# A change to a kernel

A Trainium2 kernel in raw Bass. Each change is traced through the code before it is run; then its result is given, and at the end why.

## The inputs

From the reference program:

~~~python
D_MODEL = 1024
BATCH = 1
SEQ = 1024
DEPTH = 1
DEC_BATCH = 8
DEC_SEQ = 1
PAST_LEN = 2048
PAGE_SIZE = 128
HEAD_DIM = 64
ROT_DIM = HEAD_DIM // 4
ROPE_THETA = 500000.0
A_HEADS = 8
A_KV_HEADS = 2
A_GROUP = A_HEADS // A_KV_HEADS
IDX_HEADS = 8
IDX_DIM = 32
IDX_ROT_DIM = IDX_DIM // 4
TOPK_MAX = 256
B_WINDOWS = (128, 512, 2048)
B_DILATIONS = (1, 4, 16)
B_GROUPS = 3
B_HPG = 4
B_HEADS = B_GROUPS * B_HPG
QBLK = 128
MOE_GROUPS = 4
EXPERTS_PER_GROUP = 4
N_EXPERTS = MOE_GROUPS * EXPERTS_PER_GROUP
TOP_IN_GROUP = 2
D_EXPERT = 256
ALPHA = (2.0 * DEPTH) ** 0.25
BETA = (8.0 * DEPTH) ** -0.25
LN_EPS = 1e-5
A_WIDTH = A_HEADS * HEAD_DIM
B_OUT_WIDTH = B_HPG * HEAD_DIM
IN_SIZES = (A_HEADS * HEAD_DIM, A_KV_HEADS * HEAD_DIM, A_KV_HEADS * HEAD_DIM,
            IDX_HEADS * IDX_DIM, IDX_DIM, IDX_HEADS,
            B_HEADS * HEAD_DIM, B_HEADS * HEAD_DIM, B_HEADS * HEAD_DIM,
            D_MODEL, D_MODEL)
IN_WIDTH = sum(IN_SIZES)
~~~

The reference program's inputs, by name, type and shape:

~~~text
x_prompt: float32 [1, 1024, 1024]
x_sample: float32 [8, 1, 1024]
cache_k: float32 [1, 160, 128, 2, 64]
cache_v: float32 [1, 160, 128, 2, 64]
cache_idx_k: float32 [1, 160, 128, 32]
state_win1: float32 [1, 8, 128, 2, 4, 64]
state_win2: float32 [1, 8, 512, 2, 4, 64]
state_win3: float32 [1, 8, 2048, 2, 4, 64]
page_table: int32 [8, 16]
c_prompt: float32 [1, 1024]
c_sample: float32 [8, 1024]
w_ada: float32 [1, 1024, 6144]
b_ada: float32 [1, 6144]
w_in: float32 [1, 1024, 5416]
w_up_a: float32 [1, 512, 1024]
w_up_b: float32 [1, 256, 1024]
w_o: float32 [1, 1024, 1024]
ln1_g: float32 [1, 1024]
ln1_b: float32 [1, 1024]
ln2_g: float32 [1, 1024]
ln2_b: float32 [1, 1024]
w_rg: float32 [1, 1024, 4]
b_rg: float32 [1, 4]
w_re: float32 [1, 1024, 16]
b_re: float32 [1, 16]
w1: float32 [1, 16, 1024, 256]
w3: float32 [1, 16, 1024, 256]
w2: float32 [1, 16, 256, 1024]
~~~

## The kernel

This version passes the check below. Parts that the changes do not touch are left out, as marked.

~~~python
import numpy as np
import concourse.bass as bass
from concourse import mybir
F32 = mybir.dt.float32
F32R = mybir.dt.float32r
BF16 = mybir.dt.bfloat16
I32 = mybir.dt.int32
ACT = mybir.ActivationFunctionType
ALU = mybir.AluOpType
AX = mybir.AxisListType
P = 128
D = 1024
KD = D // P
T = 1024
NT = T // P
NS = 8
# ... lines 17 to 36 left out
CA = 2 * AW + 40
# ... lines 38 to 43 left out
class Chain:
# ... lines 45 to 57 left out
    def leave(self, turns):
        assert self.n - self.start == self.steps, (self.n - self.start, self.steps)
        self.at, self.n = 0, self.start + turns * self.steps
class Arena:
    def __init__(self, nc):
        self.offsets = {}
        self.nc, self.off, self.end = nc, (nc.sbuf_base + 63) // 64 * 64, nc.sbuf_usable_end
    def __call__(self, name, shape, dt=F32):
        size = {F32: 4, F32R: 4, I32: 4, BF16: 2}[dt] * int(np.prod(shape[1:]))
        h = self.nc.alloc_sbuf_tensor_at(name, shape, dt, offset=self.off)
        self.offsets[name] = self.off
        self.off = (self.off + size + 63) // 64 * 64
        assert self.off <= self.end, (name, self.off - self.end)
        return h
    def rest(self, name, shape):
        return self.nc.alloc_sbuf_tensor_at(name + "_rest", shape, F32R, offset=self.offsets[name])
# ... lines 74 to 84 left out
def split(chain, vec, x, high, rest):
    chain.link(vec.tensor_copy(high, x))
    return vec.tensor_tensor(rest, x, high.bitcast(F32), ALU.subtract)
# ... lines 88 to 91 left out
def declare(nc, ins, outs):
# ... lines 93 to 100 left out
    k.sb = Arena(nc)
    sb = k.sb
# ... lines 103 to 124 left out
    k.mod_f = sb("mod_f", [P, 2 * KD, NS + 1])
# ... lines 126 to 135 left out
def place_sparse(k):
    sb = k.sb
# ... lines 138 to 143 left out
    k.xt_a = [sb(f"xt{u}", [P, KD, P]) for u in range(2)]
    k.ht_a = [sb(f"ht{u}", [P, KD, P]) for u in range(2)]
    sb.off = loads
# ... lines 147 to 156 left out
    k.w_b_hi0 = k.nc.alloc_sbuf_tensor_at("w_b_high_first", [P, KD, CB], F32R, offset=sb.offsets["w_b1"])
    k.w_b_hi = k.nc.alloc_sbuf_tensor_at("w_b_high_next", [P, KD, CB], F32R, offset=sb.offsets["w_b0"])
    k.w_b_lo = [sb.rest(f"w_b{g}", [P, KD, CB]) for g in range(BG)]
    k.iq_t = sb("iq_t", [P, 2, T])
    k.ik_t = sb("ik_t", [P, T])
# ... lines 162 to 166 left out
    here, sb.off = sb.off, k.hs_at
    k.hs = sb("hs_t", [P, KD, NS])
    sb.off = here
# ... lines 170 to 180 left out
def stage_modulation(k):
    nc, sb, ins = k.nc, k.sb, k.ins
    sb.off = k.mark_w_b
# ... lines 184 to 190 left out
    assert sb.off <= k.mark_index
# ... lines 192 to 201 left out
    with nc.Block(no_gpsimd_drain=True) as block:
# ... lines 203 to 215 left out
        def _(act):
# ... lines 217 to 220 left out
            for c in range(NCH):
# ... lines 222 to 224 left out
                nc.scalar.copy(quarters[c % 2][:], bank(k, c % 2)).then_inc(quarters_taken, 1)
# ... lines 226 to 249 left out
        def _(dve):
# ... lines 251 to 254 left out
            for c in range(NCH):
                dve.wait_ge(sum_done, c + 1)
                out = bank(k, 2 + c % 2)
                for j in range(4):
                    f = 4 * c + j
                    ins_ = dve.tensor_scalar(k.mod_f[:, f, :], out[:, j * 9:j * 9 + 9], bias_f[:, f:f + 1],
                                             1.0 if f >= KD else 0.0, ALU.add, ALU.add)
                ins_.then_inc(evac_done, 1)
    sb.off = k.after_w_a
# ... lines 264 to 271 left out
def stage_project_sparse(k):
    nc, sb, ins, outs = k.nc, k.sb, k.ins, k.outs
    xt, ht, w_a = k.xt_a, k.ht_a, k.w_a
    here, sb.off = sb.off, sb.offsets["w_b1"]
    w_hi = sb("w_a_high", [P, KD, CA], F32R)
    ht_hi = [sb(f"ht_high{u}", [P, KD, P], F32R) for u in range(2)]
    assert sb.off <= k.mark_b
    sb.off = here
    w_lo, ht_lo = sb.rest("w_a", [P, KD, CA]), [sb.rest(f"ht{u}", [P, KD, P]) for u in range(2)]
# ... lines 281 to 285 left out
    assert sb.off <= k.pages_at
    k.pages = nc.alloc_sbuf_tensor_at("page_list", [1, NS * NPG], I32, offset=k.pages_at)
    here, sb.off = sb.off, sb.offsets["w_b0"]
    k.kt_early = [sb(f"keys_t{h}", [P, NS, 256]) for h in range(EARLY_HALVES)]
    assert sb.off <= sb.offsets["w_b1"]
    sb.off = here
    k.early_at = sb.off
    pieces = [nc.alloc_sbuf_tensor_at("index_keys_t0", [P, 4, 512], F32, offset=sb.offsets["s_a"]), sb("index_keys_t1", [P, 2, 512]),
              nc.alloc_sbuf_tensor_at("index_keys_t2", [P, 2, 512], F32, offset=k.spare_at)]
    k.ikt_first = pieces[0]
    k.ikt = {b: pieces[p][:, i, :] for b, (p, i) in {0: (0, 0), 4: (0, 1), 1: (0, 2), 2: (0, 3), 3: (1, 0), 5: (1, 1), 6: (2, 0), 7: (2, 1)}.items()}
    ik_rows = sb("index_key_rows", [P, NS, 4], I32)
    ik_page, ik_part = sb("index_key_page", [P, NS, 4], I32), sb("index_key_part", [P, 1], I32)
    assert sb.off <= k.pages_at, (sb.off, k.pages_at)
    S = k.semaphore
# ... lines 301 to 303 left out
    h_raw, h_high, h_ready = S("ha_raw"), S("ha_high"), S("ha_ready")
# ... lines 305 to 314 left out
    with nc.Block(no_gpsimd_drain=True) as block:
        @block.sync
        def _(sp):
# ... lines 318 to 323 left out
            for n in range(NT):
                u = n % 2
                if n + 2 < NT:
                    sp.wait_ge(h_raw, n + 1)
                    sp.dma_start(xt[u][:].rearrange("p k t -> p (k t)"), ins["x_tiles"][n + 2]).then_inc(x_loaded[u], 16)
# ... lines 329 to 343 left out
        def _(pe):
            def products(n):
# ... lines 346 to 349 left out
                for chunks in (((0, 512), (512, 512)), ((1024, 40),)):
                    if len(chunks) == 1 and n == SAMPLES_AFTER + 1:
                        pe.wait_ge(ps_taken, 1)
                    for kk in range(KD):
                        if n == 0:
                            pe.wait_ge(w_rest, kk + 1)
                        for c, w in chunks:
                            out = bank(k, 3 * u + c // 512)
                            last = matmul_split(nc, out[:, 0:w], ht_hi[u][:, kk, :], ht_lo[u][:, kk, :], w_hi[:, kk, c:c + w],
# ... lines 359 to 392 left out
        def _(act):
            def high_part(n):
                act.wait_ge(h_raw, n + 1)
                nc.scalar.copy(ht_hi[n % 2][:], ht[n % 2][:]).then_inc(h_high, 1)
            def take_queries(n):
                act.wait_ge(trans_done, n + 1)
                nc.scalar.copy(k.q_t[:, :, n * P:(n + 1) * P], bank(k, 6).rearrange("p (g c) -> p g c", g=4)).then_inc(q_taken, 1)
            for kk in range(KD):
# ... lines 401 to 403 left out
                nc.scalar.copy(w_hi[:, kk, :], w_a[:, kk, :]).then_inc(w_high, 1)
            high_part(1)
            for n in range(NT):
# ... lines 407 to 413 left out
                nc.scalar.copy(pa[u][:, 512:1024], bank(k, 3 * u + 1))
                nc.scalar.copy(pa[u][:, 1024:1056], bank(k, 3 * u + 2)[:, 0:32])
# ... lines 416 to 422 left out
        def _(dve):
            ch = Chain(dve, dve_chain)
            sh, sc = k.mod_f[:, 0:KD, NS:NS + 1], k.mod_f[:, KD:2 * KD, NS:NS + 1]
            def modulate(n):
# ... lines 427 to 430 left out
                for kk in range(KD):
                    last = dve.tensor_scalar(ht[u][:, kk, :], xt[u][:, kk, :], sc[:, kk, :], sh[:, kk, :], ALU.mult, ALU.add)
                last.then_inc(h_raw, 1)
            def take_keys(n):
# ... lines 435 to 438 left out
                ch.do(dve.tensor_copy(k.iq_t[:, :, cols], src[:, P:3 * P].rearrange("p (g c) -> p g c", g=2)))
                dve.tensor_copy(k.ik_t[:, cols], src[:, 3 * P:4 * P]).then_inc(k_taken, 1)
# ... lines 441 to 446 left out
            def take_samples():
# ... lines 448 to 458 left out
                dve.sem_inc(ps_taken, 1)
# ... lines 460 to 463 left out
            for kk in range(KD):
                dve.wait_ge(w_high, kk + 1)
                dve.tensor_tensor(w_lo[:, kk, :], w_a[:, kk, :], w_hi[:, kk, :].bitcast(F32), ALU.subtract).then_inc(w_rest, 1)
            modulate(1)
            dve.wait_ge(k.const_sem, 2 * 16)
            ch.link(dve.tensor_tensor(k.hs[:], k.xs_t[:], k.mod_f[:, KD:2 * KD, 0:NS], ALU.mult))
            dve.tensor_tensor(k.hs[:], k.hs[:], k.mod_f[:, 0:KD, 0:NS], ALU.add).then_inc(hs_ready, 1)
# ... lines 471 to 483 left out
        def _(pool):
            def rest_part(n):
                pool.wait_ge(h_high, n + 1)
                pool.tensor_tensor(ht_lo[n % 2][:], ht[n % 2][:], ht_hi[n % 2][:].bitcast(F32), ALU.subtract).then_inc(h_ready, 1)
# ... lines 488 to 504 left out
    sb.off = k.mark_index
def stage_index_scores(k):
    nc, sb, ins = k.nc, k.sb, k.ins
    retire(k)
    here, sb.off = sb.off, sb.offsets["w_b2"]
    kt = k.kt_early + [sb(f"keys_t{h}", [P, NS, 256]) for h in (3, 4, 5)]
    assert sb.off <= k.mark_b
    sb.off = here
    relu = [nc.alloc_sbuf_tensor_at("relu0", [P, 4, T], F32, offset=sb.offsets["w_b1"]), sb("relu1", [P, 4, T])]
    kt.append(nc.alloc_sbuf_tensor_at("keys_t6", [P, NS, 256], F32, offset=sb.offsets["w_b1"] + 16 * T))
    kt.append(sb("keys_t7", [P, NS, 256]))
    k.xb_at = (sb.off + 1023) // 1024 * 1024
    k.xb = [nc.alloc_sbuf_tensor_at(f"xb{u}", [P, KD, P], F32, offset=k.xb_at + 4 * D * u) for u in range(2)]
    iq_rep = nc.alloc_sbuf_tensor_at("iq_rep", [NS, IH, 4, ID], F32, offset=k.xb_at)
    sb.off = k.xb_at + 2 * 4 * D
    iq_d = sb("iq_diag", [P, NS, 4, IH])
    q_z = sb("q_placed", [P, NS, 32])
    own_kt = sb("own_kt", [P, NS])
    emask, wmask = sb("head_mask", [NS, 2, P]), sb("sum_mask", [P, 2, 32])
    spread = sb("weights_spread", [NS, 2, P])
    weight, wsum = sb("head_weight", [P, 2]), sb("sum_weights", [P, 2, 32])
    rows32 = sb("slot_scores", [32, 512])
    own = sb("own_dots", [NS, IH, ID])
    own_sum, own_score = sb("own_sum", [NS, IH]), sb("own_score", [NS, 1])
    kt_rows, kt_page, kt_part = sb("key_rows", [P, 32], I32), sb("key_page", [P, 32], I32), sb("key_part", [P, 1], I32)
    assert sb.off <= k.early_at, (sb.off, k.early_at)
    S = k.semaphore
    dots_done, relu_done, relu_used, added = S("dots_done"), S("relu_done"), S("relu_used"), S("score_added")
# ... lines 533 to 539 stand in the diff
    own_done, own_taken = S("own_scores_done"), S("own_scores_taken")
    keys_done, keys_taken = S("key_scores"), S("key_scores_taken")
    ikd_done, ikd_relu, sum_done, sum_taken = S("index_dots"), S("index_dots_relu"), S("index_sums"), S("index_sums_taken")
    own_score_ready, scores_stored = S("own_score_ready"), S("slot_scores_stored")
    w_high, w_rest_done = S("w_b0_high"), S("w_b0_rest")
    dve_chain = S("dve_chain_i")
    chunks = {t: [(c, min(512, P * (t + 1) - c)) for c in range(0, P * (t + 1), 512)] for t in range(2, NT)}
    items = [(t, g, i) for t in range(2, NT) for g in range(2) for i in range(len(chunks[t]))]
    heads = [(t, g, r) for t in range(2, NT) for g in range(2) for r in range(4)]
    proj = k.proj_s
    def items_of(t):
        return [x for x in items if x[0] == t]
# ... lines 552 to 560 left out
    with nc.Block(no_gpsimd_drain=True) as block:
        @block.sync
        def _(sp):
# ... lines 564 to 579 left out
            for u in range(2):
                sp.dma_start(k.xb[u][:].rearrange("p k t -> p (k t)"), ins["x_tiles"][u]).then_inc(xb_loaded, 16)
            sp.dma_start(k.score_d[:, 0:PAST].rearrange("b (j c) -> b j c", j=4), rows32[:]).then_inc(scores_stored, 16)
            sp.wait_ge(scores_stored, 32)
            sp.wait_ge(xb_loaded, 32)
# ... lines 585 to 597 left out
        def _(pe):
            def place_free(before):
# ... lines 600 to 609 left out
                else:
                    pe.wait_ge(relu_done, items.index(before) + 1)
            def dots(what):
                t, g, i = what
                c, w = chunks[t][i]
                for r in range(4):
                    quarter = slice(32 * r, 32 * r + 32)
                    last = nc.tensor.matmul(psum(what, r)[:, 0:w], k.iq_t[quarter, g, t * P:(t + 1) * P], k.ik_t[quarter, c:c + w],
                                            start=True, stop=True)
                last.then_inc(dots_done, 1)
# ... lines 620 to 641 left out
            def keys(which):
                pe.wait_ge(queries_ready, 1)
                for h in range(4 * which, 4 * which + 4):
                    if h >= EARLY_HALVES:
                        pe.wait_ge(kt_loaded[h], 16 * 16)
                    out = place_of(f"keys{which}")[:, (h % 4) * 256:(h % 4 + 1) * 256]
# ... lines 648 to 677 left out
                    index_keys()
                elif what == "sums":
                    index_sums()
                else:
                    dots(what)
        @block.scalar
        def _(act):
            def rectify(what):
                t, g, i = what
                c, w = chunks[t][i]
                act.wait_ge(dots_done, items.index(what) + 1)
                if i == 0 and t >= 3:
# ... lines 690 to 695 stand in the diff
                    nc.scalar.activation(k.ikt_first[:, 0:2, :], place_of(what)[:, 0:1024].rearrange("p (b c) -> p b c", b=2), ACT.Relu)\
# ... lines 697 to 702 stand in the diff
                elif what not in ("queries", "own", "sums"):
                    rectify(what)
            act.wait_ge(w_loaded, 16)
            act.wait_ge(relu_used, heads.index((NT - 1, 0, 3)) + 1)
            for kk in range(KD):
                nc.scalar.copy(k.w_b_hi0[:, kk, :], k.w_b[0][:, kk, :]).then_inc(w_high, 1)
        @block.vector
        def _(dve):
            ch = Chain(dve, dve_chain)
            part = k.page_part[:].broadcast_to([P, NS])
            dve.scalar_tensor_tensor(k.runs[:], k.page_rows[:], float(PARTS), part, ALU.mult, ALU.add).then_inc(runs_ready, 1)
            dve.wait_ge(rows_loaded, 16 * 2)
# ... lines 715 to 728 left out
            def place():
# ... lines 730 to 742 left out
                dve.sem_inc(queries_ready, 1)
            def weigh():
# ... lines 745 to 747 left out
                dve.sem_inc(own_taken, 1)
# ... lines 749 to 754 left out
            for x, (t, g, r) in enumerate(heads):
# ... lines 756 to 758 left out
                dve.wait_ge(relu_done, items.index((t, g, len(chunks[t]) - 1)) + 1)
# ... lines 760 to 762 left out
                else:
                    dve.wait_ge(relu_used, x)
                    dve.scalar_tensor_tensor(acc, relu[g][:, r, 0:width], w, acc, ALU.mult, ALU.add).then_inc(relu_used, 1)
                if h == IH - 1:
                    dve.wait_ge(relu_used, x + 1)
                    dve.tensor_tensor(acc[:, width - P:width], acc[:, width - P:width], k.causal[:], ALU.add)\
                        .then_inc(added, 1)
                if t == 2 and h == 0:
                    prepare()
                if t == 3 and h == 3:
                    place()
                if t == 4 and h == 3:
# ... lines 775 to 780 stand in the diff
                    .then_inc(w_rest_done, 1)
# ... lines 782 to 787 stand in the diff
    nc, sb, ins, outs = k.nc, k.sb, k.ins, k.outs
    prefix = k.thresholds[:, 0:NT - 2]
    xt = k.xb
    ht = [sb(f"hb{u}", [P, KD, P]) for u in range(2)]
    ht_lo = [sb.rest(f"hb{u}", [P, KD, P]) for u in range(2)]
    ht_hi = [sb(f"hb_high{u}", [P, KD, P], F32R) for u in range(2)]
    pb = [sb(f"pb{u}", [P, 512]) for u in range(2)]
    qk_t = [sb(f"qkb_t{r}", [P, 4, P]) for r in range(3)]
    vb = [sb(f"vb{r}", [P, BH, HD]) for r in range(3)]
    probs = [sb("probs_b0", [P, BH, 2 * P])]
    part = [sb(f"part{u}", [P, 264]) for u in range(2)]
    tmp1 = sb("tmpb1", [P, 8, ROT])
    tmp2 = sb("tmpb2", [P, 8, ROT])
    assert sb.off <= k.xb_at
    sb.off = k.xb_at + 2 * 4 * D
# ... lines 803 to 809 left out
    w_hi = {0: k.w_b_hi0, 2: k.w_b_hi, 1: k.w_b_hi}
    w_lo = k.w_b_lo
    S = k.semaphore
    x_loaded = [S("xb_loaded0"), S("xb_loaded1")]
    k_stored = [S("kb_stored0"), S("kb_stored1")]
    v_stored = [S(f"vb_stored{r}") for r in range(3)]
    flash_stored = [S("part_stored0"), S("part_stored1")]
    h_raw, h_high, h_ready = S("hb_raw"), S("hb_high_ready"), S("hb_ready")
    w_reloaded, w_high, w_rest = S("w_b1_reloaded"), S("w_b_high"), S("w_b_rest")
    qk_done, v_done, qk_taken, v_taken = S("qkb_product"), S("vb_product"), S("qkb_taken"), S("vb_taken")
    rotated, trans_done, trans_taken = S("qkb_rotated"), S("qkb_transposed"), S("qkb_t_taken")
    s_done, max_done, exp_done, pt_done = S("sb_done"), S("maxb_done"), S("expb_done"), S("ptb_done")
# ... lines 822 to 830 stand in the diff
    LANE = CB // 4
    VS = PV[:, 256:256 + LANE]
    widths = [P * (t + 1) for t in range(2, NT)]
    tiles = [(g, t) for g in (0, 2, 1) for t in range(NT)]
    N = len(tiles)
    def has_left(n):
        g, t = tiles[n]
        return (g == 0 and t > 0) or (g == 1 and t % 2 == 1)
    def row_of(n):
        return tiles[n][0] * NT + tiles[n][1]
    lefts = [sum(has_left(m) for m in range(n)) for n in range(N + 1)]
    with nc.Block(no_gpsimd_drain=True) as block:
        @block.sync
        def _(sp):
            def load(n):
                sp.dma_start(xt[n % 2][:].rearrange("p k t -> p (k t)"), ins["x_tiles"][row_of(n)]).then_inc(x_loaded[n % 2], 16)
# ... lines 847 to 874 left out
        def _(pe):
            def products(n, out, first, last_col, kk):
                g, u = tiles[n][0], n % 2
                return matmul_split(nc, out, ht_hi[u][:, kk, :], ht_lo[u][:, kk, :], w_hi[g][:, kk, first:last_col],
# ... lines 879 to 932 left out
                        for q in range(4):
                            last = nc.tensor.matmul(VS[32 * q:32 * q + NS, :], k.hs[:, kk, :],
                                                    w[:, kk, q * LANE:(q + 1) * LANE].bitcast(F32),
                                                    start=kk == 0 and m == 0, stop=kk == KD - 1 and m == 1,
                                                    tile_position=(0, 32 * q), skip_group_check=True)
                last.then_inc(samples_done, 1)
            for n in range(N):
                change = n and n % NT == 0
                if change:
                    scores(n - 1)
                    values(n - 2)
                if n:
# ... lines 945 to 952 stand in the diff
                last.then_inc(qk_done, 1)
                if n >= 1 and not change:
                    scores(n - 1)
                if n >= 2 and not change:
                    values(n - 2)
                if n:
                    pe.wait_ge(v_taken, n)
                for kk in range(KD):
                    last = products(n, V[:, 0:256], 512, 768, kk)
                last.then_inc(v_done, 1)
                if n >= 1:
                    transposes_of_probs(n - 1)
# ... lines 965 to 975 left out
        def _(act):
            sh, sc = k.mod_f[:, 0:KD, NS:NS + 1], k.mod_f[:, KD:2 * KD, NS:NS + 1]
            def exps(n):
                w = 2 * P if has_left(n) else P
                act.wait_ge(max_done, n + 1)
                for h in range(BH):
                    at = (h % 2) * 512 + (h // 2) * w
                    last = nc.scalar.activation(probs[n % 2][:, h, 0:w], SC[:, at:at + w], ACT.Exp,
                                                bias=part[n % 2][:, 256 + h:257 + h], accum_out=part[n % 2][:, 260 + h:261 + h])
                last.then_inc(exp_done, 1)
            def take_probs(n):
                act.wait_ge(pt_done, n + 1)
                nc.scalar.copy(probs_t[n % 2][:, 0:4, :], PT[:, 0:512].rearrange("p (m c) -> p m c", c=P)).then_inc(pt_taken_a, 1)
            def modulate(n):
                if n >= 2:
                    act.wait_ge(x_loaded[n % 2], 16 * (n // 2))
                    act.wait_ge(v_done, n - 1)
                for kk in range(KD):
                    last = nc.scalar.activation(ht[n % 2][:, kk, :], xt[n % 2][:, kk, :], ACT.Identity,
                                                bias=sh[:, kk, :], scale=sc[:, kk, :])
                last.then_inc(h_raw, 1)
# ... lines 997 to 1010 stand in the diff
                if n and n % NT == 0:
                    g = tiles[n][0]
                    act.wait_ge(v_done, n)
                    act.wait_ge(w2_loaded if g == 2 else w_reloaded, 16)
                    for kk in range(KD):
                        nc.scalar.copy(w_hi[g][:, kk, :], k.w_b[g][:, kk, :]).then_inc(w_high, 1)
                act.wait_ge(qk_done, n + 1)
                if n >= 2:
                    act.wait_ge(k_stored[n % 2], 16 * (n // 2))
                nc.scalar.mul(pb[n % 2][:, 0:256], QK[:, 0:256], 0.125)
                nc.scalar.copy(pb[n % 2][:, 256:512], QK[:, 256:512]).then_inc(qk_taken, 1)
                if n >= 1:
# ... lines 1023 to 1026 left out
                nc.scalar.copy(vb[n % 3][:].rearrange("p h d -> p (h d)"), V[:, 0:256]).then_inc(v_taken, 1)
# ... lines 1028 to 1036 left out
        def _(pool):
            def rest_part(n):
                pool.wait_ge(h_high, n + 1)
                pool.tensor_tensor(ht_lo[n % 2][:], ht[n % 2][:], ht_hi[n % 2][:].bitcast(F32), ALU.subtract).then_inc(h_ready, 1)
            def copy_window(g, b, first, last):
                n = (WIN[g] - 1) * 512 // 16
                pool.dma_start(outs[f"win{g}_s"][b, first * n:last * n].rearrange("(a c) -> a c", c=n),
                               ins[f"win{g}"][b, 512 + first * n:512 + last * n].rearrange("(a c) -> a c", c=n)).then_inc(k.win_copied, 16)
            rest_part(1)
            for n in range(N):
                pool.wait_ge(rotated, n + 1)
                if n and n + 1 < N:
                    rest_part(n + 1)
                b, c = n // 3, n % 3
                copy_window(2, b, *((0, 6), (6, 11), (11, 16))[c])
                if c:
                    copy_window(2 - c, b, 0, 16)
        @block.vector
# ... lines 1055 to 1067 stand in the diff
            ch.link(dve.memset(bit[:], -1))
            ch.link(dve.tensor_tensor(level[:], prefix, bit[:].broadcast_to([P, NT - 2]), ALU.bitwise_xor))
            def search(turn):
                step, part_no = turn
                for j in (2 * part_no, 2 * part_no + 1):
                    w = widths[j]
                    ch.wait(1)
                    ch.do(dve.tensor_scalar(hits[j % 2][:, 0:w], k.scores[:, k.score_off[j]:k.score_off[j] + w],
                                            level[:, j:j + 1].bitcast(F32), 0.0, ALU.is_ge, ALU.add, accum_out=count[:, j:j + 1]))
                if part_no == 2:
                    ch.wait()
                    ch.link(dve.tensor_scalar(keep[:], count[:], float(TOPK), None, ALU.is_ge))
# ... lines 1080 to 1117 left out
            for n in range(N):
                if n and n % NT == 0:
                    g = tiles[n][0]
                    for kk in range(KD):
                        dve.wait_ge(w_high, (n // NT - 1) * KD + kk + 1)
                        dve.tensor_tensor(w_lo[g][:, kk, :], k.w_b[g][:, kk, :], w_hi[g][:, kk, :].bitcast(F32), ALU.subtract)\
# ... lines 1124 to 1128 left out
                dve.sem_inc(rotated, 1)
# ... lines 1130 to 1145 left out
    sb.off = k.mark_w_b
def stage_attend_prompt(k):
    nc, sb, ins, outs = k.nc, k.sb, k.ins, k.outs
# ... lines 1149 to 1160 left out
    bias = [sb(f"bias{u}", [P, T], BF16) for u in range(2)]
# ... lines 1162 to 1175 left out
    after, sb.off = sb.off, here
    parts = sb("parts", [P, BG, NT, 264])
    assert after <= sb.off
# ... lines 1179 to 1186 left out
    assert sb.off <= k.kw_at, (sb.off, k.kw_at)
    here, sb.off = sb.off, k.kw_at
    k.kw = [sb(f"k_window{g}", [P, NS, 2, P]) for g in range(BG)]
    sb.off = sb.offsets["scores"]
    k.vw = [sb(f"v_window{g}", [P, NS, 256]) for g in range(2)]
    assert sb.off <= k.end_sparse
    sb.off = here
    k.score_at = sb.offsets["above"]
    k.score = nc.alloc_sbuf_tensor_at("score_rows", [P, PAST + 1], F32, offset=k.score_at)
    assert k.score_at + 4 * (PAST + 1) <= sb.offsets["room"]
    S = k.semaphore
# ... lines 1198 to 1222 left out
    with nc.Block(no_gpsimd_drain=True) as block:
# ... lines 1224 to 1286 left out
        def _(pe):
            def scores(m):
# ... lines 1289 to 1295 left out
                for n in range(2):
                    if m:
                        pe.wait_ge(exp_done, 2 * m - 1 + n)
                    if t >= 2:
                        for c, w in chunks:
                            nc.tensor.matmul(SC[n][:, c:c + w], k.big[:], bias[t % 2][:, c:c + w], start=True, stop=False,
# ... lines 1302 to 1312 left out
            def transposes(m, which):
                t, g = pairs[m]
                pe.wait_ge(exp_done, 2 * m + 2)
                for i in which:
# ... lines 1317 to 1376 left out
        def _(act):
            def exps(m):
                t, g = pairs[m]
                width = P * (t + 1)
                for n in range(2):
# ... lines 1382 to 1385 left out
                    nc.scalar.activation(probs[m % 2][:, n, 0:width], SC[n][:, 0:width], ACT.Exp, bias=top[:, t, h:h + 1],
                                         accum_out=den[:, t, h:h + 1]).then_inc(exp_done, 1)
            def take_probs(m, which):
                if m >= 2:
                    act.wait_ge(pv_done, m - 1)
                for i in which:
# ... lines 1392 to 1394 left out
                    nc.scalar.copy(probs_t[m % 2][:, a:b, :], PT[n_group % 2][:, 0:(b - a) * P].rearrange("p (j c) -> p j c", c=P))\
                        .then_inc(pt_taken, 1)
            def take_spread(t):
# ... lines 1398 to 1400 left out
                nc.scalar.copy(spread[:], X.rearrange("p (g c) -> p g c", g=4)).then_inc(spread_taken, 1)
# ... lines 1402 to 1415 left out
        def _(dve):
# ... lines 1417 to 1436 left out
            def make_bias(t, part):
# ... lines 1438 to 1450 left out
                else:
# ... lines 1452 to 1454 left out
                    dve.scalar_tensor_tensor(bias[t % 2][:, 0:width], above[:, 0:width], -1.0, equal[:, 0:width], ALU.add, ALU.add)\
# ... lines 1456 to 1474 left out
            def merge(step):
                if step == 0:
# ... lines 1477 to 1479 left out
                    for g in range(BG):
                        last = dve.tensor_tensor(lift[:, g], low[:], m_of[g], ALU.subtract)
# ... lines 1482 to 1526 left out
            dve.sem_inc(level_final, 1)
# ... lines 1528 to 1536 left out
    sb.off = k.mark_attend
def stage_attend_samples(k):
    nc, sb, ins = k.nc, k.sb, k.ins
# ... lines 1540 to 1542 left out
    here, sb.off = sb.off, k.mark_sparse
# ... lines 1544 to 1547 left out
    assert sb.off <= sb.offsets["scores"]
    sb.off = here
# ... lines 1550 to 1556 left out
    assert sb.off <= k.score_at, (sb.off, k.score_at)
    sb.off = k.score_at
    probs_t = sb("probs_st", [P, RUN, P])
    sb.off = max(sb.off, k.score_at + 4 * W + 63) // 64 * 64
    vp = [sb(f"v_rows{b}", [P, RUN, P]) for b in range(NS)]
    q_z = sb("q_b_placed", [P, BG, 2, NS, 32])
    assert sb.off <= k.kw_at, (sb.off, k.kw_at)
    sb.off = k.kw_at
    probs_bt = sb("probs_sbt", [P, BG, P])
    yb_rows = sb("yb_rows_s", [P, 256])
    S = k.semaphore
# ... lines 1568 to 1582 left out
    with nc.Block(no_gpsimd_drain=True) as block:
# ... lines 1584 to 1661 left out
        def _(act):
            act.wait_ge(high_b_ready, 1)
            nc.scalar.activation(probs_b[:], B[2][:, 0:KB + BG], ACT.Exp, bias=high_b[:], accum_out=total_b[:]).then_inc(expb_done, 1)
            act.wait_ge(pbt_done, 1)
            nc.scalar.copy(probs_bt[:], B[3][:, 0:KB].rearrange("p (g c) -> p g c", g=BG)).then_inc(pbt_taken, 1)
            act.wait_ge(high_ready, 1)
            nc.scalar.activation(sa[:], sa[:], ACT.Exp, bias=high[:], accum_out=total[:]).then_inc(expa_done, 1)
            for n in range(RUN // 4):
                act.wait_ge(pt_done, n + 1)
                nc.scalar.copy(probs_t[:, 4 * n:4 * n + 4, :], PT[n % 2].rearrange("p (j c) -> p j c", c=P)).then_inc(pt_taken, 1)
        @block.vector
        def _(dve):
# ... lines 1674 to 1707 left out
            dve.sem_inc(yb_ready, 1)
# ... lines 1709 to 1723 left out
            dve.sem_inc(ya_ready, 1)
# ... lines 1725 to 1730 left out
    sb.off = k.mark_attend
def stage_mix(k):
    nc, sb, ins = k.nc, k.sb, k.ins
# ... lines 1734 to 1737 left out
    sb.off = k.mark_sparse
# ... lines 1739 to 1741 left out
    assert sb.off <= k.mark_w_b
    sb.off = k.mark_attend
# ... lines 1744 to 1746 left out
    first, second = sb.offsets["w_mix0"], sb.offsets["w_mix_high0"]
    k.w_o_at = [first, first + 8 * D, second, second + 8 * D]
    k.w_o_early = [nc.alloc_sbuf_tensor_at(f"w_o{kk}", [P, D], F32, offset=k.w_o_at[kk // 2 * 2] + 4 * D * (kk % 2)) for kk in range(4)]
    k.w_o_early_rest = [nc.alloc_sbuf_tensor_at(f"w_o{kk}_rest", [P, D], F32R, offset=k.w_o_at[kk // 2 * 2] + 4 * D * (kk % 2))
                        for kk in range(4)]
    slab_hi.append(sb("w_mix_high1", [P, 22, P], F32R))
    h_hi = sb("h_high", [P, KD, T + NS], F32R)
# ... lines 1754 to 1759 left out
    S = k.semaphore
    x_loaded, w_loaded = [S(f"xn_loaded{kk}") for kk in range(KD)], [S("w_mix_loaded0"), S("w_mix_loaded1")]
    high_ready, first_high, w_first = S("mix_high_ready"), S("mix_first_high"), S("w_mix_first_split")
# ... lines 1763 to 1768 left out
    with nc.Block(no_gpsimd_drain=True) as block:
# ... lines 1770 to 1812 left out
        def _(act):
            act.wait_ge(w_loaded[0], 16)
            nc.scalar.copy(slab_hi[0][:, 0:FIRST], slab[0][:, 0:FIRST]).then_inc(first_high, 1)
            for c in range(CH):
                cols, prompt = slice(c * W, (c + 1) * W), slice(c * W, min((c + 1) * W, T))
                for kk in range(KD):
                    if c == 0:
                        act.wait_ge(x_loaded[kk], 16)
                    nc.scalar.activation(h_t[:, kk, prompt], h_t[:, kk, prompt], ACT.Identity, bias=k.mod_f[:, kk, NS:NS + 1],
                                         scale=k.mod_f[:, KD + kk, NS:NS + 1]).then_inc(h_raw, 1)
# ... lines 1823 to 1825 left out
                    nc.scalar.copy(h_hi[:, kk, cols], h_t[:, kk, cols]).then_inc(high_ready, 1)
                nc.scalar.copy(ya_hi[:, :, cols], k.ya_t[:, :, cols]).then_inc(high_ready, 1)
                nc.scalar.copy(yb_hi[:, :, cols], k.yb_t[:, :, cols]).then_inc(high_ready, 1)
# ... lines 1829 to 1835 left out
        def _(dve):
            ch = Chain(dve, S("dve_chain_m"))
            dve.sem_inc(taken, 2)
            ch.link(dve.tensor_tensor(h_t[:, :, T:T + NS], k.xs_t[:], k.mod_f[:, KD:2 * KD, 0:NS], ALU.mult))
            dve.tensor_tensor(h_t[:, :, T:T + NS], h_t[:, :, T:T + NS], k.mod_f[:, 0:KD, 0:NS], ALU.add).then_inc(samples_ready, 1)
# ... lines 1841 to 1848 left out
            dve.wait_ge(first_high, 1)
            dve.tensor_tensor(slab_lo[0][:, 0:FIRST], slab[0][:, 0:FIRST], slab_hi[0][:, 0:FIRST].bitcast(F32), ALU.subtract)\
                .then_inc(w_first, 1)
            for c in range(CH):
                cols = slice(c * W, (c + 1) * W)
                for kk in range(KD):
                    dve.wait_ge(high_ready, c * (KD + 2) + kk + 1)
                    dve.tensor_tensor(h_lo[:, kk, cols], h_t[:, kk, cols], h_hi[:, kk, cols].bitcast(F32), ALU.subtract).then_inc(h_ready, 1)
# ... lines 1857 to 1859 left out
                dve.tensor_tensor(ya_lo[:, :, cols], k.ya_t[:, :, cols], ya_hi[:, :, cols].bitcast(F32), ALU.subtract).then_inc(y_split, 1)
                dve.wait_ge(high_ready, c * (KD + 2) + KD + 2)
                dve.tensor_tensor(yb_lo[:, :, cols], k.yb_t[:, :, cols], yb_hi[:, :, cols].bitcast(F32), ALU.subtract).then_inc(y_split, 1)
# ... lines 1863 to 1884 left out
    sb.off = k.mark_mix
def stage_out(k):
    nc, sb, ins = k.nc, k.sb, k.ins
    N = NT + 1
    EARLY = len(k.w_o_early)
    sb.off = k.mark_sparse
    w_hi = [sb(f"w_o_high{kk}", [P, D], F32R) for kk in range(KD)]
    assert sb.off <= k.w_o_at[0]
    sb.off = k.w_o_at[1]
# ... lines 1894 to 1897 left out
    assert sb.off <= k.w_o_at[2]
    sb.off = k.w_o_at[3]
    k.logits = sb("logits", [P, N, 4 + NE])
    k.eps = sb("eps", [P, 1])
    assert sb.off <= k.mark_w_b
    sb.off = k.mark_w_b
    xr, y, h2 = [[sb(f"{n}_row{u}", [P, D]) for u in range(2)] for n in ("x", "y", "h2")]
    assert sb.off <= k.mark_attend
    sb.off = k.mark_mix
# ... lines 1907 to 1913 left out
    S = k.semaphore
# ... lines 1915 to 1925 left out
    with nc.Block(no_gpsimd_drain=True) as block:
# ... lines 1927 to 1995 left out
        def _(act):
            def high_part(t):
                if t >= 2:
                    act.wait_ge(o_done, t - 1)
                nc.scalar.copy(mix_hi[t % 2][:], k.mix_t[:, :, t * P:(t + 1) * P]).then_inc(mix_high, 1)
            def normalize(t):
                n, u = rows(t), t % 2
                act.wait_ge(var_ready, t + 1)
                nc.scalar.activation(rstd[u][0:n, :], mom[u][0:n, 1:2], ACT.Sqrt, bias=k.eps[0:n, :]).then_inc(root_done, 1)
                act.wait_ge(norm_ready, t + 1)
                nc.scalar.activation(y[u][0:n, :], y[u][0:n, :], ACT.Identity, bias=shift[u][0:n, :], scale=rstd[u][0:n, :])\
                    .then_inc(z_done, 1)
            def take_transposed(t):
# ... lines 2009 to 2012 left out
                nc.scalar.copy(h2_t[:, :, 0:n], TRB.rearrange("p (a c) -> p a c", a=KD)[:, :, 0:n]).then_inc(t_taken, 1)
            high_part(0)
            for kk in range(KD):
                act.wait_ge(wo_loaded[kk], 16)
                nc.scalar.copy(w_hi[kk][:], w_o[kk][:]).then_inc(w_high, 1)
# ... lines 2018 to 2026 left out
        def _(dve):
            ch = Chain(dve, S("dve_chain_o"))
            def rest_part(t):
                dve.wait_ge(mix_high, t + 1)
                dve.tensor_tensor(mix_lo[t % 2][:], k.mix_t[:, :, t * P:(t + 1) * P], mix_hi[t % 2][:].bitcast(F32), ALU.subtract)\
# ... lines 2032 to 2055 left out
            def scale(t):
# ... lines 2057 to 2084 left out
            for kk in range(KD):
                dve.wait_ge(w_high, kk + 1)
                dve.tensor_tensor(w_lo[kk][:], w_o[kk][:], w_hi[kk][:].bitcast(F32), ALU.subtract).then_inc(w_rest, 1)
# ... lines 2088 to 2092 left out
            for t in range(N):
# ... lines 2094 to 2096 left out
                scale(t)
# ... lines 2098 to 2111 left out
    sb.off = k.mark_mix
# ... lines 2113 to 2117 left out
def stage_route(k):
    nc, sb, ins = k.nc, k.sb, k.ins
    A = NT + 1
    sb.off = k.mark_w_b
# ... lines 2122 to 2128 left out
    sb.off = k.mark_sparse
# ... lines 2130 to 2139 left out
    which = sb("which", [P, A])
# ... lines 2141 to 2143 left out
    before = sb("before", [P, A, NE])
# ... lines 2145 to 2153 left out
    assert sb.off <= k.w_o_at[3]
    sb.off = MOE_AT(k)
    k.w_moe = sb("w_moe", [P, MOE_RING * MOE_COLS])
    S = k.semaphore
# ... lines 2158 to 2165 left out
    with nc.Block(no_gpsimd_drain=True) as block:
# ... lines 2167 to 2197 left out
        def _(dve):
            ch = Chain(dve, S("dve_chain_r"))
            dve.wait_ge(first_loaded, 16)
            def one_hot(out, x, best, n):
                ch.link(dve.tensor_tensor(eq[:, :, 0:n], x, over(best, n), ALU.is_equal))
                ch.link(dve.tensor_tensor(eq[:, :, 0:n], eq[:, :, 0:n], first[:, 0:n].unsqueeze(1).broadcast_to([P, A, n]), ALU.mult))
                ch.link(dve.tensor_reduce(which[:], eq[:, :, 0:n], AX.X, ALU.max))
                ch.link(dve.tensor_tensor(out, eq[:, :, 0:n], over(which[:], n), ALU.is_equal))
            gl = k.logits[:, :, 0:4]
            ch.link(dve.tensor_reduce(gmax[:], gl, AX.X, ALU.max))
            dve.tensor_tensor(gd[:], gl, over(gmax[:], 4), ALU.subtract).then_inc(gd_ready, 1)
# ... lines 2209 to 2219 left out
            dve.tensor_tensor(diff[:], top[:, 1], top[:, 0], ALU.subtract).then_inc(diff_ready, 1)
# ... lines 2221 to 2246 left out
            ch.link(dve.tensor_tensor(base[:], bend[:], nb[:], ALU.subtract))
# ... lines 2248 to 2279 left out
    sb.off = k.mark_route
def stage_experts(k):
    nc, sb, ins = k.nc, k.sb, k.ins
# ... lines 2283 to 2285 left out
    sb.off = k.mark_sparse
# ... lines 2287 to 2293 left out
    assert sb.off <= k.w_o_at[3]
    sb.off = k.mark_route
    rows_hi, rows_lo = [[sb(f"moe_rows_{n}{u}", [P, KD, P], F32R) for u in range(2)] for n in ("high", "rest")]
    assert sb.off <= k.mark_attend
    k.slot_rows_d = nc.dram_tensor("slot_rows", [SLOTS, D], F32).ap()
    S = k.semaphore
# ... lines 2300 to 2307 left out
    with nc.Block(no_gpsimd_drain=True) as block:
# ... lines 2309 to 2332 left out
        def _(pool):
            def gather(j, u):
                pool.wait_ge(tokens_ready, j + 1)
                pool.sem_inc(turns, 1)
# ... lines 2337 to 2346 left out
        def _(pe):
# ... lines 2348 to 2383 left out
            pe.sem_inc(y_done, 2)
# ... lines 2385 to 2400 left out
        def _(act):
            act.sem_inc(y_a, 1)
# ... lines 2403 to 2407 left out
            def high_unit(j, c, at, first=False):
                if not first:
                    act.wait_ge(unit_used, UNITS * j - UNITS + c + 1)
                nc.scalar.copy(w_hi[:, c, :], w[:, bass.ds(at + c * UW, UW)]).then_inc(hi_ready, 1)
            def take_rows(j, u):
                for c in range(2):
                    act.wait_ge(xt_done, 2 * j + c + 1)
                    nc.scalar.copy(rows_hi[u][:, 4 * c:4 * c + 4, :], XT[:, c * 512:(c + 1) * 512].rearrange("p (a c) -> p a c", a=4))\
# ... lines 2416 to 2419 left out
            def take_act(j, u):
                act.wait_ge(at_done, j + 1)
                nc.scalar.copy(hid_t[u][:], AT[:, 0:256].rearrange("p (a c) -> p a c", a=2)).then_inc(at_taken, 1)
            def take_y(j, u, turn, at):
                act.wait_ge(y_done, j + 3)
                act.wait_ge(y_stored[u], 16 * turn + 16)
                nc.scalar.copy(yo[u][:, 0:512], Y[:, 0:512]).then_inc(y_a, 1)
# ... lines 2427 to 2438 left out
            for u in range(2):
                act.sem_inc(y_stored[u], 16)
# ... lines 2441 to 2462 left out
        def _(dve):
            ch = Chain(dve, S("dve_chain_e"))
            dve.sem_inc(y_v, 1)
# ... lines 2466 to 2470 left out
            def rest_unit(j, c, at):
                dve.wait_ge(hi_ready, UNITS * j + c + 1)
                dve.tensor_tensor(w_lo[:, c, :], w[:, bass.ds(at + c * UW, UW)], w_hi[:, c, :].bitcast(F32), ALU.subtract)\
                    .then_inc(lo_ready, 1)
            def take_rows(j, u, place=True):
                for c in range(2):
# ... lines 2477 to 2480 left out
                    dve.tensor_tensor(rows_lo[u][:, part, :], XT[:, c * 512:(c + 1) * 512].rearrange("p (a c) -> p a c", a=4),
                                      rows_hi[u][:, part, :].bitcast(F32), ALU.subtract).then_inc(xt_lo, 1)
# ... lines 2483 to 2516 left out
    sb.off = k.mark_route
def stage_combine(k):
    nc, sb, ins, outs = k.nc, k.sb, k.ins, k.outs
# ... lines 2520 to 2522 left out
    sb.off = k.mark_sparse
    g = [[sb(f"expert_row{c}{u}", [P, D]) for u in range(R)] for c in range(2)]
    out = [sb(f"y_out{u}", [P, D]) for u in range(V)]
    assert sb.off <= k.w_o_at[3]
    sb.off = k.mark_mix
    mod_s, mod_bc = sb("mod_s2", [NS, D]), sb("mod_bc2", [P, D])
    ln_g, ln_b = sb("ln2_g", [P, D]), sb("ln2_b", [P, D])
    copy, square = sb("y_copy", [P, D]), sb("y_squares", [P, D])
    weights = [sb(f"weights_spread2{c}", [P, N, P]) for c in range(2)]
    total, spread, rstd, shift = [[sb(f"{n}2{u}", [P, 1]) for u in range(2)] for n in ("row_sum", "square_sum", "rstd", "minus_mean")]
    S = k.semaphore
# ... lines 2534 to 2544 left out
    with nc.Block(no_gpsimd_drain=True) as block:
# ... lines 2546 to 2564 left out
        def _(pool):
# ... lines 2566 to 2575 left out
            def offset(i):
# ... lines 2577 to 2581 left out
            for i in range(N + 1):
                if i + R < N:
                    gather(i + R)
                if i >= 1 and by_pool(i - 1):
                    offset(i - 1)
# ... lines 2587 to 2603 left out
        def _(act):
# ... lines 2605 to 2609 left out
            def sum_row(i):
                n = rows(i)
                act.wait_ge(res_ready, i + 1)
                nc.scalar.activation(copy[0:n, :], psum(i), ACT.Identity, accum_out=total[i % 2][0:n, :]).then_inc(sum_ready, 1)
            def sum_squares(i):
                n = rows(i)
                act.wait_ge(mean_ready, i + 1)
                nc.scalar.activation(square[0:n, :], psum(i), ACT.Square, bias=shift[i % 2][0:n, :],
                                     accum_out=spread[i % 2][0:n, :]).then_inc(squared, 1)
                act.wait_ge(squared, i + 1)
                nc.scalar.activation(rstd[i % 2][0:n, :], spread[i % 2][0:n, :], ACT.Sqrt, bias=k.eps[0:n, :], scale=1.0 / D)\
# ... lines 2621 to 2827 left out
def kernel(**inputs):
    import concourse.bacc as bacc
    from concourse.bass_utils import run_bass_kernel_spmd
    ins = lay_out({name: np.asarray(a) for name, a in inputs.items()})
    ins = {name: np.ascontiguousarray(a) for name, a in ins.items()}
    nc = bacc.Bacc("TRN2", target_bir_lowering=False, num_devices=1)
    in_aps = {name: nc.dram_tensor(name, list(a.shape), mybir.dt.from_np(a.dtype), kind="ExternalInput").ap()
              for name, a in ins.items()}
    out_aps = {name: nc.dram_tensor(name, list(shape), F32, kind="ExternalOutput").ap() for name, shape in OUT_SHAPES.items()}
# ... lines 2837 to 2839 left out
~~~

## The check

Each version is built for the chip and then run in the instruction-level simulator with its race detector on. The run must end, and the outputs must be finite and agree with the reference within bounds. A version can fail by a data race, a semaphore race, a deadlock, NaN or inf, wrong values, a read of memory that it has not written, or a refusal by the build. The simulator fills memory that was never written with NaN and refuses most reads of bytes that still belong to an earlier tile.

## Change 1, to the kernel above

~~~diff
--- before.py
+++ after.py
@@ -533,7 +533,10 @@
     rows_loaded, masks_loaded, runs_ready, kt_rows_ready = S("key_pages_loaded"), S("index_masks_loaded"), S("runs_ready"), S("kt_rows_ready")
     kt_loaded = {h: S(f"keys_t_loaded{h}") for h in (3, 4, 5)}
     kt_loaded.update({h: k.pool_semaphore(f"keys_t_gathered{h}") for h in (6, 7)})
-    xb_loaded = S("xb_first_loaded")
+    xb_loaded, hb_raw, hb_high, hb_rest = S("xb_first_loaded"), S("hb_first_raw"), S("hb_first_high"), S("hb_first_rest")
+    hb0 = nc.alloc_sbuf_tensor_at("hb_first", [P, KD, P], F32, offset=sb.offsets["iq_t"])
+    hb0_hi = nc.alloc_sbuf_tensor_at("hb_first_high", [P, KD, P], F32R, offset=sb.offsets["ik_t"])
+    hb0_lo = nc.alloc_sbuf_tensor_at("hb_first_rest", [P, KD, P], F32R, offset=sb.offsets["iq_t"])
     w_loaded = S("w_b0_loaded")
     cleared, rows_ready, rows_done, queries_ready = S("si_cleared"), S("si_rows_ready"), S("si_rows_transposed"), S("si_queries_ready")
     spread_ready, weight_done, wsum_ready = S("weights_spread_ready"), S("head_weight_done"), S("sum_weights_ready")
@@ -690,6 +693,15 @@
                     act.wait_ge(relu_used, heads.index((t - 1, g, 3)) + 1)
                 nc.scalar.activation(relu[g][:, :, c:c + w], place_of(what).rearrange("p (b c) -> p b c", b=4)[:, :, 0:w], ACT.Relu)\
                     .then_inc(relu_done, 1)
+            def first_tile():
+                act.wait_ge(dots_done, len(items))
+                act.wait_ge(xb_loaded, 32)
+                for kk in range(KD):
+                    last = nc.scalar.activation(hb0[:, kk, :], k.xb[0][:, kk, :], ACT.Identity, bias=k.mod_f[:, kk, NS:NS + 1],
+                                                scale=k.mod_f[:, KD + kk, NS:NS + 1])
+                last.then_inc(hb_raw, 1)
+                act.wait_ge(hb_raw, 1)
+                nc.scalar.copy(hb0_hi[:], hb0[:]).then_inc(hb_high, 1)
             for what in turns:
                 if what == "index":
                     act.wait_ge(ikd_done, 1)
@@ -697,6 +709,8 @@
                         .then_inc(ikd_relu, 1)
                 elif what in ("keys0", "keys1"):
                     which = int(what[-1])
+                    if which:
+                        first_tile()
                     act.wait_ge(keys_done, which + 1)
                     act.wait_ge(sum_done, 1)
                     nc.scalar.copy(k.sa[:, which * 1024:(which + 1) * 1024], place_of(what)[:, 0:1024]).then_inc(keys_taken, 1)
@@ -775,6 +789,8 @@
                     weigh()
                 if t == 5 and h == 3:
                     take_sums()
+            dve.wait_ge(hb_high, 1)
+            dve.tensor_tensor(hb0_lo[:], hb0[:], hb0_hi[:].bitcast(F32), ALU.subtract).then_inc(hb_rest, 1)
             for kk in range(KD):
                 dve.wait_ge(w_high, kk + 1)
                 dve.tensor_tensor(k.w_b_lo[0][:, kk, :], k.w_b[0][:, kk, :], k.w_b_hi0[:, kk, :].bitcast(F32), ALU.subtract)\
@@ -782,6 +798,7 @@
             dve.wait_ge(relu_used, len(heads))
             dve.wait_ge(runs_ready, 1)
             dve.wait_ge(w_rest_done, KD)
+            dve.wait_ge(hb_rest, 1)
     release_old(k)
     sb.off = k.mark_b
 def stage_dilated(k):
@@ -822,9 +839,7 @@
     pt_taken_a, pt_taken_v, pv_done, part_ready = S("ptb_taken_act"), S("ptb_taken_dve"), S("pvb_done"), S("part_ready")
     samples_done, samples_taken = S("samples_b_product"), S("samples_b_taken")
     w2_loaded = S("w_b2_loaded")
-    first_raw, second_raw = S("hb_first_raw"), S("hb_first_raw_dve")
-    first_high, first_rest = S("hb_first_high"), S("hb_first_rest")
-    HALF = KD // 2
+    assert (sb.offsets["hb0"], sb.offsets["hb_high0"]) == (sb.offsets["iq_t"], sb.offsets["ik_t"])
     dve_chain = S("dve_chain_b")
     k.win_copied = k.pool_semaphore("windows_copied")
     QK, V, TR, SC, PT, PV = bank(k, 0), bank(k, 1), bank(k, 2), bank(k, 3, 2), bank(k, 5, 2), bank(k, 7)
@@ -945,8 +960,6 @@
                     pe.wait_ge(h_ready, n)
                     pe.wait_ge(qk_taken, n)
                 for kk in range(KD):
-                    if n == 0 and kk % HALF == 0:
-                        pe.wait_ge(first_rest, kk // HALF + 1)
                     if change:
                         pe.wait_ge(w_rest, (n // NT - 1) * KD + kk + 1)
                     last = products(n, QK, 0, 512, kk)
@@ -997,14 +1010,8 @@
             def high_part(n):
                 act.wait_ge(h_raw, n + 1)
                 nc.scalar.copy(ht_hi[n % 2][:], ht[n % 2][:]).then_inc(h_high, 1)
-            for kk in range(HALF):
-                last = nc.scalar.activation(ht[0][:, kk, :], xt[0][:, kk, :], ACT.Identity, bias=sh[:, kk, :], scale=sc[:, kk, :])
-            last.then_inc(first_raw, 1)
-            act.wait_ge(first_raw, 1)
-            nc.scalar.copy(ht_hi[0][:, 0:HALF], ht[0][:, 0:HALF]).then_inc(first_high, 1)
-            act.wait_ge(second_raw, 1)
             act.sem_inc(h_raw, 1)
-            nc.scalar.copy(ht_hi[0][:, HALF:KD], ht[0][:, HALF:KD]).then_inc(h_high, 1)
+            act.sem_inc(h_high, 1)
             modulate(1)
             high_part(1)
             for n in range(N):
@@ -1055,13 +1062,6 @@
         def _(dve):
             ch = Chain(dve, dve_chain)
             sh, sc = k.mod_f[:, 0:KD, NS:NS + 1], k.mod_f[:, KD:2 * KD, NS:NS + 1]
-            for kk in range(HALF, KD):
-                last = dve.tensor_scalar(ht[0][:, kk, :], xt[0][:, kk, :], sc[:, kk, :], sh[:, kk, :], ALU.mult, ALU.add)
-            last.then_inc(second_raw, 1)
-            dve.wait_ge(first_high, 1)
-            dve.tensor_tensor(ht_lo[0][:, 0:HALF], ht[0][:, 0:HALF], ht_hi[0][:, 0:HALF].bitcast(F32), ALU.subtract).then_inc(first_rest, 1)
-            dve.wait_ge(h_high, 1)
-            dve.tensor_tensor(ht_lo[0][:, HALF:KD], ht[0][:, HALF:KD], ht_hi[0][:, HALF:KD].bitcast(F32), ALU.subtract).then_inc(first_rest, 1)
             ch.do(dve.memset(prefix, -1))
             ch.do(dve.memset(count[:], 0.0))
             ch.do(dve.memset(keep[:], 0))
~~~

### Trace

1. The diff, in order.
 - Index stage setup: new semaphores `hb_raw`, `hb_high`, `hb_rest`. New tensors are `hb0` and `hb0_lo` at `iq_t`'s offset and `hb0_hi` at `ik_t`'s.
 - ACT: `first_tile()` reads `k.xb[0]` and `mod_f`, and writes `hb0` and `hb0_hi`.
 - ACT turns: `first_tile()` runs before the waits of `keys1`.
 - DVE: after the heads it waits `hb_high`, writes `hb0_lo` and increments `hb_rest`. At the block's end it waits `hb_rest`.
 - Dilated setup: four semaphores and `HALF` go, and an assert on two offsets arrives.
 - PE: the `first_rest` waits for n == 0 go.
 - ACT: the work on tile 0 goes, and two `sem_inc` stand for it.
 - DVE: its half of tile 0 goes.

2. Sizes. `[P, KD, P]` in 4-byte elements is 8*128*4 = 4096 bytes per partition. `iq_t` is 2*1024*4 = 8192 bytes and `ik_t` is 4096. So `hb0` and `hb0_lo` cover `iq_t[:, 0, :]`, and `hb0_hi` covers exactly `ik_t`. None reaches a neighbour.

3. Does the dilated stage find tile 0 there? `ht` is two buffers of 4096 bytes, allocated first from `k.mark_b`, then `ht_hi`. That puts `hb_high0` 8192 bytes past `hb0`, the same distance as `iq_t` to `ik_t`. The assert requires both equalities. The line that sets `k.mark_b` is left out, but `iq_t` follows the `w_b` buffers, whose users assert `sb.off <= k.mark_b`, which agrees. `sb.rest("hb0")` takes the offset of `hb0`, so `ht_lo[0]` names the bytes of `hb0_lo`.

4. Are bytes written as `hb_first_high` and `hb_first_rest` readable as `hb_high0` and `hb0_rest`? These are fixed-address SBUF tensors, not pool tiles, with the same shape, dtype and layout. Every byte of both is written: `hb0_hi[:]` by the ACT copy, `hb0_lo[:]` by the DVE subtraction. No NaN fill remains under them. Nothing printed in the dilated stage reads `ht[0]` before `modulate(2)` writes it.

5. Write after read on `iq_t` and `ik_t`. Printed readers are the `dots` matmuls, each item ending in `last.then_inc(dots_done, 1)`. `first_tile` waits `dots_done >= len(items)`. The Trainium skill's TensorE page says matmuls complete in program order, so the last item's increment covers all of them. The sample work uses `iq_rep`, `iq_diag` and `q_placed` by their names; its bodies are partly left out, and no printed one names `iq_t`. This closes on that count.

6. Does that wait deadlock? ACT stops at turn `keys1` until every dot is done, while PE needs `relu_done` from ACT to free PSUM places. If `keys1` follows all items in `turns`, PE has what it needs: every `rectify` precedes on ACT, and its `relu_used` waits are fed by DVE, which needs nothing from `keys1`. The definition of `turns` is left out. After the loop ACT waits `w_loaded`, then overwrites `w_b1`, which holds relu0 and `keys_t6`. The latter is safe only because `keys_done >= 2` was waited in `keys1`. This is consistent with `keys1` as a closing turn but does not prove it. If several items came after it, ACT and PE would hang. An open risk.

7. `xb_loaded >= 32` on ACT. SP issues two loads of 16 each, and 32 is the full total, so no partial count can meet it. SP's waits before these loads are left out. The address of `xb` is shared with `iq_rep`, which belongs to the sample queries, well before the end. The loads do not need `keys1`'s bytes, so no cycle appears in the printed lines. SP's later waits on scores come after the issue.

8. ACT inside `first_tile`. Eight activations write `hb0`; the last increments `hb_raw` and `act.wait_ge(hb_raw, 1)` precedes the copy that reads `hb0`. ACT is strict FIFO per the PSUM page, so the last completion covers the eight. The scale and bias are `[P,1]` slices of `mod_f`, in the same form as in `stage_mix`: bias index kk, scale index KD + kk. The removed code used `sh[kk]` and `sc[kk]`, which are the same elements. No arithmetic changes for the lower half. The upper half moves from a DVE multiply-add to ACT, a rounding difference at most.

9. DVE. `dve.wait_ge(hb_high, 1)` follows the copy, which itself followed `hb_raw`, so both inputs are complete. Output `hb0_lo` lies exactly on `hb0`, element on element, with two tensor inputs. The skill's VectorE page gives `tensor_tensor` no 2-port mode, so no half is written ahead of its read. All operands start at partition 0. The PE reader comes in the next block.
 Does DVE block ACT? ACT's later waits are `keys_done`, `sum_done`, `w_loaded` and `relu_used`. DVE finished all heads before this wait, so the needed `relu_used` value is independent of it. PE's `keys1` product is issued without any `hb` wait.

10. Block crossing. DVE waits `hb_rest >= 1` before leaving, which also covers `hb_high` and `hb_raw`. The block ends with all engines joined, and PE's first product at n == 0 needs no wait for tile 0. At n == 1 PE waits `h_ready >= 1`. Pool's first contribution is `rest_part(1)`, so the count matches.

11. Counters on ACT in the dilated stage. `sem_inc(h_raw)` gives 1 and `modulate(1)` gives 2; `high_part(1)` waits 2. `sem_inc(h_high)` gives 1 and `high_part(1)` gives 2; `rest_part(1)` waits 2. A middle trip: n = 8 gives 9 and `rest_part(8)` waits 9. Last, n = 23: 24. Could `sem_inc` firing early, as a sequencer instruction, release something? A waiter for 1 would only reuse `xb[0]`, whose reader finished in the prior block. A waiter for 2 needs tile 1's real completion too. No early release follows.

12. Reuse of tile 0's buffers. `modulate(2)` writes `ht[0]` after `v_done >= 1`, hence after all products of tile 0. `high_part(2)` follows it. The removed DVE block carried no wait for anything but tile 0; the `memset` of `prefix`, `count` and `keep` that follows touches other buffers.

13. Leftover names. `HALF`, `first_rest`, `first_high`, `first_raw` and `second_raw` appear in no remaining printed line. Three semaphores more in one stage and four fewer in the next is small; the total cannot be formed.

14. Weighing. The riskiest new access is the write of `hb0` and `hb0_hi` over the live index queries and keys, closed by `act.wait_ge(dots_done, len(items))`. The remaining doubt is the unseen order of `turns` against that same wait, a hang if `keys1` is not near the end. The printed lines show no fault, so the forecast is a pass.

Verdict before the run: it passes the check (chance of passing: 80 in 100).

### Result

The version read memory that it had not written, or went out of bounds.

~~~text
RuntimeError: Attempt to read data for sbuf tensor hb_high0_3684 (id: 98) accessed memory that's potentially conflicting with
  - hb_first_high_2309 (line 538, 
~~~

## Trying a fix

The message, cut after "(line 538, ", names `hb_high0_3684` as the tensor being read and `hb_first_high_2309` as the conflicting one. In the index stage ACT writes `hb0_hi`, allocated as "hb_first_high". The dilated stage allocates `hb_high0` over those bytes, and its n == 0 products read `ht_hi[0]`. Change 1 removed the writes through that tensor, so the bytes still belong to the earlier one; equal addresses, which the new assert proves, do not pass ownership. Step 4 dismissed this. `ht_lo[0]` has the same slip: `hb_first_rest` is written and `hb0_rest` read. A repair must make PE read through the written handles, as `xt = k.xb` does for the inputs. Substituting all three handles keeps the early work and the arena's layout; copying or recomputing tile 0 would give it up.

~~~diff
--- before.py
+++ after.py
@@ -538,4 +538,5 @@
     hb0_hi = nc.alloc_sbuf_tensor_at("hb_first_high", [P, KD, P], F32R, offset=sb.offsets["ik_t"])
     hb0_lo = nc.alloc_sbuf_tensor_at("hb_first_rest", [P, KD, P], F32R, offset=sb.offsets["iq_t"])
+    k.hb_first = [hb0, hb0_hi, hb0_lo]
     w_loaded = S("w_b0_loaded")
     cleared, rows_ready, rows_done, queries_ready = S("si_cleared"), S("si_rows_ready"), S("si_rows_transposed"), S("si_queries_ready")
@@ -809,4 +810,5 @@
     ht_lo = [sb.rest(f"hb{u}", [P, KD, P]) for u in range(2)]
     ht_hi = [sb(f"hb_high{u}", [P, KD, P], F32R) for u in range(2)]
+    ht[0], ht_hi[0], ht_lo[0] = k.hb_first
     pb = [sb(f"pb{u}", [P, 512]) for u in range(2)]
     qk_t = [sb(f"qkb_t{r}", [P, 4, P]) for r in range(3)]
~~~

The first products now read exactly the tensors that ACT and DVE wrote, and later even tiles write and read through those same handles. Addresses, arena space and semaphore counts stay unchanged; the replaced tensors remain as unused reservations. `w_b_hi0` already survives the later allocation of `w_a_high` over its bytes, so unused overlaps should be harmless. The left-out dilated lines could still hide a race or a wait on tile 0, a modest risk. Chance of passing: 87 in 100.

The patched version passed the check.

The run confirms that reading tile 0 through the written handles passes the check; the patched version was not run on a chip. Instructions, addresses and order stay the same, so only the ownership check is answered, and nothing of the change is given up. "Change 1 removed the writes through that tensor" holds for tile 0 alone: `high_part(2)` still writes `ht_hi[0]`. No run tested the `ht_lo[0]` substitution alone.

## Why change 1 failed

The deciding rule is the check's own: most reads of bytes that still belong to an earlier tile are refused, and the run applies it to fixed-address tensors by the tensor last written. Before the change the dilated stage's ACT and DVE lines wrote tile 0 through `ht_hi[0]` and `ht_lo[0]` themselves, which gave those tensors the bytes before PE's first product. That this product is the refused read is likely. By the code's addresses a chip would read the right bytes in the failing version too.

The trace in hindsight. Step 4 went wrong. It asked the right question and closed it with "These are fixed-address SBUF tensors, not pool tiles, with the same shape, dtype and layout". It assumed without support that the earlier-tile rule covers only pool tiles and that matching bytes suffice. Step 3 proved equal addresses, which is not ownership; its rest view "names the bytes of `hb0_lo`" is true for bytes only. Step 14 then ranked the overwrite of `iq_t` and `ik_t` as riskiest and left the renamed read out.

Step 6's possible hang is not borne out: the patched version keeps the same `first_tile()` and `turns`, and its run ended. The sizes in step 2 and the semaphore counts in step 11 hold. Step 13 is false for one name: `first_high` still appears in `stage_mix`. That stage defines its own as `S("mix_first_high")`, so nothing is left undefined and this played no part in the failure.

To carry over. When a change moves a buffer's producer into an earlier stage that allocates its own tensor at the same offset, check that the first read uses the handle that was written; an assert that the offsets are equal does not satisfy this simulator's ownership check.
